# A change to a kernel

A Trainium2 kernel in Tile. Each change is traced through the code before it is run; then its result is given, and at the end why.

## The inputs

From the reference program:

~~~python
D_MODEL = 1024
BATCH = 1
SEQ = 1024
DEPTH = 2
GRID_W = 64
N_HEADS = 16
N_KV_HEADS = 4
HEAD_DIM = D_MODEL // N_HEADS
GROUP = N_HEADS // N_KV_HEADS
Q_BLOCK = 128
ROPE_THETA = 10000.0
ATTN_QKV = N_HEADS * HEAD_DIM + 2 * N_KV_HEADS * HEAD_DIM
GLA_HEADS = 4
GLA_DK = D_MODEL // 2 // GLA_HEADS
GLA_DV = D_MODEL // GLA_HEADS
GLA_QK = GLA_HEADS * GLA_DK
GLA_V = GLA_HEADS * GLA_DV
GATE_RANK = 16
GATE_TAU = 16.0
GLA_CHUNK = 64
GLA_IN = 2 * GLA_QK + 2 * GLA_V + 2 * GATE_RANK
D_FF = 4 * D_MODEL
N_MIXERS = 2
N_ATTN = (DEPTH + 1) // 2
N_GLA = DEPTH // 2
EPS = 1e-6
kernel_name = 'hybrid_gqa_axialrope_bigla_sqrelu'
_drawn_inputs = setup_inputs
def setup_inputs(seed: int = 0) -> dict:
    key = jax.random.key(seed)
    ks = jax.random.split(key, 16)
    nrm = lambda k, shape, fan_in: jax.random.normal(k, shape, jnp.float32) * (fan_in ** -0.5)
    gain = lambda k, shape: 1.0 + 0.05 * jax.random.normal(k, shape, jnp.float32)
    return {
        'x': jax.random.normal(ks[0], (BATCH, SEQ, D_MODEL), jnp.float32),
        'norm_mix': gain(ks[1], (DEPTH, D_MODEL)),
        'norm_mlp': gain(ks[2], (DEPTH, D_MODEL)),
        'attn_w_qkv': nrm(ks[3], (N_ATTN, D_MODEL, ATTN_QKV), D_MODEL),
        'attn_q_norm': gain(ks[4], (N_ATTN, HEAD_DIM)),
        'attn_k_norm': gain(ks[5], (N_ATTN, HEAD_DIM)),
        'attn_w_o': nrm(ks[6], (N_ATTN, N_HEADS * HEAD_DIM, D_MODEL), N_HEADS * HEAD_DIM),
        'gla_w_in': nrm(ks[7], (N_GLA, D_MODEL, GLA_IN), D_MODEL),
        'gla_w_gate_up': nrm(ks[8], (N_GLA, 2, GATE_RANK, GLA_QK), GATE_RANK),
        'gla_b_gate': 0.1 * jax.random.normal(ks[9], (N_GLA, 2, GLA_QK), jnp.float32),
        'gla_out_norm': gain(ks[10], (N_GLA, GLA_DV)),
        'gla_w_o': nrm(ks[11], (N_GLA, GLA_V, D_MODEL), GLA_V),
        'mlp_w_in': nrm(ks[12], (DEPTH, D_MODEL, D_FF), D_MODEL),
        'mlp_w_out': nrm(ks[13], (DEPTH, D_FF, D_MODEL), D_FF),
        'final_norm': gain(ks[14], (D_MODEL,)),
    }
def setup_inputs(seed=0):
    import zlib
    import numpy as np
    out = dict(_drawn_inputs(seed))
    spreads = {}
    factors = {'attn_q_norm': 8.0, 'attn_k_norm': 8.0, 'gla_b_gate': 3.001, 'gla_out_norm': 2.938}
    for name, (base, spread) in spreads.items():
        noise = np.random.default_rng([zlib.crc32(name.encode()), seed]).standard_normal(out[name].shape)
        drawn = base * np.exp(spread * noise) if base else spread * noise
        out[name] = __import__('jax').numpy.asarray(drawn.astype(out[name].dtype))
    for name, factor in factors.items():
        out[name] = (out[name] * factor).astype(out[name].dtype)
    return out
~~~

## The kernel

This version passes the check below. Parts that the changes do not touch are left out, as marked.

~~~python
# ... lines 1 to 5 stand in the diff
from concourse.masks import make_identity
F32 = mybir.dt.float32
F32R = mybir.dt.float32r
AF = mybir.ActivationFunctionType
ALU = mybir.AluOpType
AX = mybir.AxisListType
PSUM = bass.MemoryType.PSUM
DRAM = bass.MemoryType.DRAM
P = 128
D = 1024
S = 1024
KT = D // P
HN = S // 2
HALF = (slice(0, HN), slice(HN, S))
# ... lines 20 to 26 stand in the diff
C_MIX0, C_MLP0, C_MIX1, C_MLP1, C_FIN, C_QA, C_QB, C_KA, C_KB, C_OUT, NCOL = 0, 8, 16, 24, 32, 40, 41, 42, 43, 44, 46
def trunk_kernel(tc, xT, wqk, wv, wo, win0, wout0, gqk, gv, gvz, gr, gate, gwo, win1, wout1, cols, rope, cmat, yT):
    nc = tc.nc
    def pool_of(stack, name, bufs=1, side=None):
# ... lines 31 to 40 stand in the diff
        colt = const.tile([P, NCOL], F32, name="colt")
        nc.sync.dma_start(out=colt, in_=cols)
        gneg = const.tile([P, NCOL], F32, name="gneg")
        nc.vector.tensor_scalar_mul(gneg, colt, -0.5)
        ident = const.tile([P, P], F32, name="ident")
        make_identity(nc, ident)
        ones_f = const.tile([P, P], F32, name="ones_f")
        nc.vector.memset(ones_f, 1.0)
        ones = const.tile([P, P], F32R, name="ones")
        nc.scalar.copy(out=ones, in_=ones_f)
        epst = const.tile([P, 1], F32, name="epst")
        nc.vector.memset(epst, EPS)
        PS_BUFS = {"a": 4, "b": 2, "c": 2}
        def bank(tag):
            return psum.tile([P, HN], F32, tag=tag, name="ps_" + tag, bufs=PS_BUFS[tag])
        def split(hi, lo, src, leng=None):
# ... lines 57 to 63 stand in the diff
            wl = pl.tile([P, D], F32R, tag=tag + "l", name=tag + "l")
            split(wh[:, :n], wl[:, :n], raw[:, :n])
            return wh, wl
        def mm3(ps, wh, wl, xh, xl, start, stop):
            nc.tensor.matmul(ps, wh, xh, start=start, stop=False)
            nc.tensor.matmul(ps, wh, xl, start=False, stop=False)
            nc.tensor.matmul(ps, wl, xh, start=False, stop=stop)
        def proj(tag, w, x, half):
            ps = bank(tag)
            for k in range(KT):
                ks = slice(k * P, k * P + P)
                mm3(ps, w[0][:, ks], w[1][:, ks], x[0][k][half], x[1][k][half], k == 0, k == KT - 1)
            return ps
        def halves(n):
# ... lines 78 to 87 stand in the diff
            nc.vector.scalar_tensor_tensor(out=out, in0=t, scalar=-3.0, in1=r0, op0=ALU.add, op1=ALU.mult)
            return out
        class SumSquares:
# ... lines 91 to 110 stand in the diff
            def rms(self, n, out=None):
                return newton(self.total(ones), n, out)
        def gain_split(h, g, xh, xl, k, half, sums=None):
            xh[k][half] = big.tile([P, HN], F32R, tag="hi", name="xh")
            xl[k][half] = big.tile([P, HN], F32R, tag="lo", name="xl")
            gk = colt[:, g + k : g + k + 1]
            nc.scalar.activation(out=xh[k][half], in_=h, func=AF.Copy, scale=gk)
            if sums:
                sums.add(h)
            nc.vector.scalar_tensor_tensor(out=xl[k][half], in0=h, scalar=gk, in1=xh[k][half].bitcast(F32), op0=ALU.mult, op1=ALU.subtract)
        def by_token(r, half, rt):
            ps = bank("c")
            for i in range(4):
                nc.tensor.transpose(ps[:, i * P : i * P + P], r[:, i * P : i * P + P], ident)
            nc.scalar.activation(out=rt[:, half * 4 : half * 4 + 4], in_=ps.rearrange("p (a b) -> p a b", b=P)[:, :, 0], func=AF.Copy, scale=-0.5)
# ... lines 126 to 131 stand in the diff
            xh, xl, xr = halves(KT), halves(KT), halves(KT)
            rx = pool.tile([P, 2, HN], F32, name="rx")
            rx2 = pool.tile([P, 2, HN], F32, name="rx2")
            rt = const.tile([P, NCH], F32, name="rt")
            xstack = at.enter_context(ExitStack())
            xpool = pool_of(xstack, "xpool", 16)
            wk = [load_w(wqk[8])]
            for half in range(2):
                for k in range(KT):
                    xr[k][half] = xpool.tile([P, HN], F32, tag="xr", name="xr")
                    nc.sync.dma_start(out=xr[k][half], in_=xT[k][:, HALF[half]])
                if half == 0:
                    wk.append(load_w(wqk[9]))
            for half in range(2):
                for k in range(KT):
# ... lines 147 to 150 left out
            def x_squares(half):
                for k in range(KT):
                    xsums[half].add(xr[k][half], xr[k][half])
                xsums[half].parts(*[pool.tile([P, HN], F32R, tag=f"qo{2 * half + i}", name="xsq") for i in range(2)])
# ... lines 155 to 187 left out
            def load_q(h):
# ... lines 189 to 191 left out
                src, rows = q_dram[h // 4], slice((h % 4) * 32, (h % 4) * 32 + 32)
# ... lines 193 to 203 left out
            def max_end(h):
# ... lines 205 to 208 left out
                row = sp.tile([8, P], F32R, tag="row", name="row")
# ... lines 210 to 212 left out
            blk_f = pool.tile([P, HN], F32, tag="t2", name="blk_f")[:, :P]
            nc.sync.dma_start(out=blk_f, in_=rope[:, 2 * S :])
            nc.scalar.copy(out=blk, in_=blk_f)
            def qk_tile(t, w=None):
                w = w or [load_w(wqk[2 * t]), load_w(wqk[2 * t + 1])]
                ga, gb = (C_KA, C_KB) if t == 4 else (C_QA, C_QB)
                for half in range(2):
# ... lines 220 to 223 left out
                    sums = SumSquares(nc.vector)
# ... lines 225 to 237 left out
            def products(half, a, b):
                cc, ss = tabs[:, 0, HALF[half]], tabs[:, 1, HALF[half]]
                out = []
                for i, (u, v, op) in enumerate(((a, b, ALU.subtract), (b, a, ALU.add))):
                    t1 = pool.tile([P, HN], F32, tag=f"t1{i}", name="t1", bufs=2)
                    t2 = pool.tile([P, HN], F32, tag="t2", name="t2")
# ... lines 244 to 248 left out
            def rotate(t, half, sums, ab, out):
                sl = HALF[half]
# ... lines 251 to 254 left out
                for i, t1 in enumerate(out):
                    nc.vector.scalar_tensor_tensor(out=t1, in0=t1, scalar=(0.25 if t == 4 else 0.03125), in1=r, op0=ALU.mult, op1=ALU.mult)
                    hi = pool.tile([P, HN], F32R, tag=f"qo{i}", name="qoh")
                    lo = pool.tile([P, HN], F32R, tag=f"qo{2 + i}", name="qol")
                    split(hi, lo, t1)
                    dst = kv_dram if t == 4 else q_dram[t]
                    nc.sync.dma_start(out=dst[i, :, sl], in_=hi.bitcast(F32))
                    nc.sync.dma_start(out=dst[2 + i, :, sl], in_=lo.bitcast(F32))
            def v_tiles():
                for c in range(NCH):
                    if c == 1:
                        rope_end()
                        ph0.close()
# ... lines 268 to 270 left out
                        if i == 15:
                            max_end(0)
                    ps = bank("a")
                    half, cs = c // 4, slice((c % 4) * P, (c % 4) * P + P)
                    for k in range(KT):
# ... lines 276 to 282 stand in the diff
                        nc.scalar.copy(out=va[:, c, i, ::2], in_=vf)
                        nc.gpsimd.tensor_tensor(out=vb[:, c, i, ::2], in0=vf, in1=va[:, c, i, ::2].bitcast(F32), op=ALU.subtract)
            qk_tile(4, wk)
            qk_tile(0, wq)
            fill = ones_f[:, None, :64].to_broadcast([P, NCH * 2, 64])
# ... lines 288 to 295 left out
            oh, ol = halves(KT), halves(KT)
            pp = pool_of(at, "pp", 4)
            qps.append(pool_of(at, "qp2", 2))
            queue = []
            def scores(h, half, c):
                g, cs, sl = h // 4, slice(c * P, c * P + P), HALF[half]
# ... lines 302 to 305 left out
                phh = pp.tile([P, HN], F32R, tag="ph", name="ph")
                pll = pp.tile([P, HN], F32R, tag="pl", name="pl")
# ... lines 308 to 313 left out
                (nc.vector if c % 2 == 0 else nc.gpsimd).tensor_tensor(out=pll, in0=p, in1=phh.bitcast(F32), op=ALU.subtract)
                queue.append((h, half, c, phh, pll))
            def values():
                h, half, c, phh, pll = queue.pop(0)
                g = h // 4
                if c == 0:
                    out_bank[0] = bank("c")
                po = out_bank[0]
                two = slice(g % 2, g % 2 + 2)
                mm3(po, va[:, c, g // 2, two].rearrange("p a d -> p (a d)"), vb[:, c, g // 2, two].rearrange("p a d -> p (a d)"),
                    phh, pll, c == 0, c == NCH - 1)
                if c < NCH - 1:
                    return
                if h % 2 == 0:
# ... lines 328 to 335 stand in the diff
                nc.scalar.activation(out=r0[srow], in_=r0[srow], func=AF.Exp, scale=-1.0)
                nc.vector.tensor_tensor(out=tt[srow], in0=po[srow], in1=r0[srow], op=ALU.mult)
                nc.vector.scalar_tensor_tensor(out=tt[orow], in0=tt[srow], scalar=-2.0, in1=r0[srow], op0=ALU.add, op1=ALU.mult)
                nc.vector.scalar_tensor_tensor(out=r0[orow], in0=po[orow], scalar=-1.0, in1=tt[orow], op0=ALU.mult, op1=ALU.mult)
                rows = bot if h % 2 else top_
                nc.scalar.copy(out=dst_h[rows], in_=r0[orow])
                src = r0
                if rows != orow:
                    nc.scalar.copy(out=tt[rows], in_=r0[orow])
                    src = tt
                nc.vector.tensor_tensor(out=dst_l[rows], in0=src[rows], in1=dst_h[rows].bitcast(F32), op=ALU.subtract)
            out_bank = [None]
            unit = 16
            for step in range(256):
                h = step // 16
                scores(h, step // 8 % 2, step % 8)
                while unit < min(256, step + LEAD):
# ... lines 353 to 360 left out
                    unit += 1
                if len(queue) > LAG:
                    values()
            while queue:
# ... lines 365 to 508 stand in the diff
            cm = gc.tile([P, 2 * P], F32, name="cm")
            nc.sync.dma_start(out=cm, in_=cmat)
            mask = cm[:, :P].bitcast(mybir.dt.uint32)
            diag = cm[:, P:]
            zt = gc.tile([98, S], F32R, name="zt")
            rt = gc.tile([P, NCH], F32, name="rt")
            nc.scalar.activation(out=zt[96:98].rearrange("p (a b) -> p a b", b=P), in_=ones_f[96:98, None].to_broadcast([2, NCH, P]), func=AF.Copy)
            def log_sigmoid(ps, out=None):
                e = g2.tile([P, HN], F32, tag="ls_e", name="ls_e")
                nc.scalar.activation(out=e, in_=ps, func=AF.Abs)
                nc.scalar.activation(out=e, in_=e, func=AF.Exp, scale=-1.0)
                nc.scalar.activation(out=e, in_=e, func=AF.Ln, bias=1.0)
                o = e if out is None else out
                four = (lambda t: t.rearrange("p (a b) -> p a b", b=P)) if len(o.shape) > 2 else (lambda t: t)
                nc.vector.scalar_tensor_tensor(out=o, in0=four(ps), scalar=0.0, in1=four(e), op0=ALU.min, op1=ALU.subtract)
                return o
            def in_proj(hd, late=None):
                first = hd == 0
# ... lines 527 to 549 left out
                mid = g1.tile([P, 2, 2, NCH], F32, tag="mid", name="mid")
# ... lines 551 to 624 left out
            def sweep_back(qt, kt, lg, v):
# ... lines 626 to 629 left out
                lg, ex, mid = lg
# ... lines 631 to 642 left out
                def weights(c):
# ... lines 644 to 657 left out
                def states(c):
                    st = state[0]
                    if c < NCH - 1:
                        nc.vector.tensor_scalar(out=sb_[:, c], in0=st, scalar1=ex[:, 1, c, 2:3], scalar2=None, op0=ALU.mult)
                    if c > 0:
                        pk = bank("a")
                        nc.tensor.matmul(pk[:, :256], kns.pop(c), v[:, c], start=True, stop=True)
                        n = g2.tile([P, 256], F32, tag="st", name="st")
                        nc.scalar.activation(out=n, in_=pk[:, :256], func=AF.Copy, scale=ex[:, 1, c, 0:1])
                        if st is not None:
                            nc.vector.scalar_tensor_tensor(out=n, in0=st, scalar=ex[:, 1, c, 1:2], in1=n, op0=ALU.mult, op1=ALU.add)
                        state[0] = n
                for i in range(NCH + 2):
                    for lag, step in ((0, decays), (1, weights), (2, states)):
# ... lines 672 to 674 left out
            def gate_out(hd, half, sr, po):
                sl = HALF[half]
                sums = SumSquares(nc.vector)
                for e in range(2):
# ... lines 679 to 685 stand in the diff
                        k = 2 * hd + e
                        gh[k][half] = big.tile([P, HN], F32R, tag="hi", name="og")
# ... lines 688 to 695 stand in the diff
            def sweep_out(hd, v, sr, qe, am, sb_, kf, ex):
                late, state, sfs = None, [None], {}
                def states(c):
                    st = state[0]
                    if c < NCH - 1:
                        pk = bank("c")
                        nc.tensor.matmul(pk[:, :256], kf[:, c], v[:, c], start=True, stop=True)
                    if st is not None:
                        sf = sfs[c] = g2.tile([P, 256], F32, tag="sf", name="sf")
                        nc.vector.tensor_scalar(out=sf, in0=st, scalar1=ex[:, 0, c, 0:1], scalar2=None, op0=ALU.mult)
                    if c < NCH - 1:
                        n = g2.tile([P, 256], F32, tag="stf", name="stf")
                        nc.scalar.activation(out=n, in_=pk[:, :256], func=AF.Copy, scale=ex[:, 0, c, 2:3])
                        if st is not None:
# ... lines 710 to 712 left out
                for half in range(2):
# ... lines 714 to 728 left out
                    late = partial(gate_out, hd, half, sr, po)
                return late
            cur = in_proj(0)
            late = None
            gh, gl = halves(KT), halves(KT)
            for hd in range(4):
# ... lines 735 to 743 left out
                late = sweep_out(hd, v, sr, *core)
# ... lines 745 to 749 left out
def _layout(inp):
# ... lines 751 to 753 left out
    def tiles(w):
# ... lines 755 to 764 left out
        for part in (0, 16):
            cq.append(np.concatenate([(4 * t + j) * 64 + dim + part for j in range(4)]))
    for part in (0, 16):
# ... lines 768 to 808 left out
_OUT = (KT, P, S)
def kernel(**inputs):
# ... lines 811 to 817 left out
    for name, a in _layout(inputs).items():
        arrays[f"in_{name}_dram"] = a
        args.append(nc.dram_tensor(f"in_{name}_dram", a.shape, _mybir.dt.from_np(a.dtype), kind="ExternalInput").ap())
    args.append(nc.dram_tensor("out_dram", _OUT, F32, kind="ExternalOutput").ap())
# ... lines 822 to 825 left out
~~~

## The check

Each version is built for the chip and then run in the instruction-level simulator with its race detector on. The run must end, and the outputs must be finite and agree with the reference within bounds. A version can fail by a data race, a semaphore race, a deadlock, NaN or inf, wrong values, a read of memory that it has not written, or a refusal by the build. The simulator fills memory that was never written with NaN and refuses most reads of bytes that still belong to an earlier tile. Tile gives a tile its slot at its first write; tiles of one tag take their slots in the order in which the code first writes them, while other ready work may be reordered; a deadlock over slots is found when the kernel is built. The race detector takes semaphore waits and drains, with what follows from them, as order. Queue order serves between TensorE's matmuls and transposes, except in the row-tile case below; on another engine it does not order a compute instruction's write after an earlier compute instruction's read, whatever the distance. It also counts as data races, when nothing orders them, two engines on one PSUM bank and 32-partition quadrant, reads included; two matmuls from different row tiles of one tiling mode into one bank and quadrant; and two Pool instructions in which different Q7 cores both read or both write the same 16 partitions, the cores being counted from each operand's start partition. A wait on an engine's compute instruction covers its earlier compute instructions. Most reads of SBUF or PSUM bytes last written under another tensor's name are refused, padding included.

## Change 1, to the kernel above

~~~diff
--- before.py
+++ after.py
@@ -1,5 +1,6 @@
 from contextlib import ExitStack
 from functools import partial
+from types import SimpleNamespace
 import concourse.bass as bass
 import concourse.tile as tile
 from concourse import mybir
@@ -20,7 +21,7 @@
 EPS = 1e-6
 FF = 4096
 NFT = FF // P
-FG = 2
+NPAIR = NFT // 2
 NCH = S // P
 LEAD = 22
 LAG = 3
@@ -31,10 +32,9 @@
         return stack.enter_context(tc.tile_pool(name=name, bufs=bufs, side=side, reuse_waits="tile"))
     with ExitStack() as top:
         const = pool_of(top, "const")
-        wraw = pool_of(top, "wraw", 2)
+        env = SimpleNamespace()
         wpool = pool_of(top, "wpool", 3)
         big = pool_of(top, "big", 16)
-        tmp = pool_of(top, "tmp")
         psum = top.enter_context(tc.tile_pool(name="psum", bufs=1, space=PSUM))
         dram = top.enter_context(tc.tile_pool(name="dram", bufs=1, space=DRAM))
         nc.scalar.preload_act_table_set("natural_log_exp_and_others")
@@ -57,7 +57,7 @@
             nc.scalar.copy(out=hi, in_=src)
             (leng or nc.vector).tensor_tensor(out=lo, in0=src, in1=hi.bitcast(F32), op=ALU.subtract)
         def load_w(src, pool=None, tag="w", n=D):
-            raw = wraw.tile([P, D], F32, tag="raw", name="raw")
+            raw = env.raw.tile([P, D], F32, tag="raw", name="raw")
             nc.sync.dma_start(out=raw[:, :n], in_=src)
             pl = pool or wpool
             wh = pl.tile([P, D], F32R, tag=tag + "h", name=tag + "h")
@@ -78,10 +78,10 @@
             return [[None, None] for _ in range(n)]
         def newton(x, n, out=None):
             w = x.shape[-1]
-            r0 = tmp.tile([P, HN], F32, tag="rs_r", name="rs_r")[:, :w]
+            r0 = env.tmp.tile([P, HN], F32, tag="rs_r", name="rs_r")[:, :w]
             nc.scalar.activation(out=r0, in_=x, func=AF.Ln, bias=epst, scale=1.0 / n)
             nc.scalar.activation(out=r0, in_=r0, func=AF.Exp, scale=-0.5)
-            t = tmp.tile([P, HN], F32, tag="rs_t", name="rs_t")[:, :w]
+            t = env.tmp.tile([P, HN], F32, tag="rs_t", name="rs_t")[:, :w]
             nc.vector.scalar_tensor_tensor(out=t, in0=r0, scalar=1.0 / n, in1=r0, op0=ALU.mult, op1=ALU.mult)
             nc.vector.scalar_tensor_tensor(out=t, in0=x, scalar=n * EPS, in1=t, op0=ALU.add, op1=ALU.mult)
             out = t if out is None else out
@@ -91,20 +91,20 @@
             def __init__(self, eng):
                 self.eng, self.acc = eng, None
             def add(self, part, sq=None):
-                sq = sq or tmp.tile([P, HN], F32, tag="sq", name="sq", bufs=2)[:, : part.shape[-1]]
+                sq = sq or env.tmp.tile([P, HN], F32, tag="sq", name="sq", bufs=2)[:, : part.shape[-1]]
                 nc.scalar.activation(out=sq, in_=part, func=AF.Square)
                 if self.acc is not None:
                     self.eng.tensor_tensor(out=sq, in0=self.acc, in1=sq, op=ALU.add)
                 self.acc = sq
             def parts(self, ah=None, al=None):
-                ah = ah or tmp.tile([P, HN], F32R, tag="sqh", name="sqh")
-                al = al or tmp.tile([P, HN], F32R, tag="sql", name="sql")
+                ah = ah or env.tmp.tile([P, HN], F32R, tag="sqh", name="sqh")
+                al = al or env.tmp.tile([P, HN], F32R, tag="sql", name="sql")
                 split(ah, al, self.acc)
                 self.acc = ah, al
-            def total(self, mat):
+            def total(self, mat, tag="c"):
                 if not isinstance(self.acc, tuple):
                     self.parts()
-                ps = bank("c")
+                ps = bank(tag)
                 nc.tensor.matmul(ps, mat, self.acc[0], start=True, stop=False)
                 nc.tensor.matmul(ps, mat, self.acc[1], start=False, stop=True)
                 return ps
@@ -126,6 +126,7 @@
         kv_dram = dram.tile([4, P, S], F32, name="kv_dram")
         q_dram = [dram.tile([4, P, S], F32, name=f"q_dram{t}") for t in range(4)]
         with ExitStack() as at:
+            env.raw, env.tmp = pool_of(at, "wraw", 2), pool_of(at, "tmp")
             right = at.enter_context(ExitStack())
             ph0 = at.enter_context(ExitStack())
             pool = pool_of(ph0, "ph0")
@@ -276,7 +277,7 @@
                         ns = slice((k % 4) * 256, (k % 4) * 256 + 256)
                         mm3(ps[:, :256], xh[k][half][:, cs], xl[k][half][:, cs], wvv[k // 4][0][:, ns], wvv[k // 4][1][:, ns], k == 0, k == KT - 1)
                     pv = ps[:, :256].rearrange("p (a b d) -> p a b d", a=2, b=2)
-                    vft = tmp.tile([P, HN], F32, tag="sq", name="vf", bufs=2)
+                    vft = env.tmp.tile([P, HN], F32, tag="sq", name="vf", bufs=2)
                     for i in range(2):
                         vf = vft[:, i * P : i * P + P].rearrange("p (a d) -> p a d", a=2)
                         nc.scalar.activation(out=vf, in_=pv[:, i], func=AF.Copy, scale=rt[:, c : c + 1])
@@ -328,8 +329,8 @@
                     oh[h // 2][half] = big.tile([P, HN], F32R, tag="hi", name="oh")
                     ol[h // 2][half] = big.tile([P, HN], F32R, tag="lo", name="ol")
                 dst_h, dst_l = oh[h // 2][half], ol[h // 2][half]
-                r0 = tmp.tile([P, HN], F32, tag="rs_r", name="r0")
-                tt = tmp.tile([P, HN], F32, tag="rs_t", name="tt")
+                r0 = env.tmp.tile([P, HN], F32, tag="rs_r", name="r0")
+                tt = env.tmp.tile([P, HN], F32, tag="rs_t", name="tt")
                 top_, bot = slice(0, 64), slice(64, P)
                 orow, srow = (bot, top_) if g % 2 else (top_, bot)
                 nc.scalar.activation(out=r0[srow], in_=po[srow], func=AF.Ln)
@@ -365,144 +366,346 @@
                 values()
             right.close()
         h_dram = dram.tile([KT, P, S], F32, name="h_dram")
-        def finish(hidden, todo, ht, hid, wout, nn, pool):
-            f0 = NFT - 4
-            ws = []
-            while todo:
-                f, half = todo.pop(0)
-                hidden(f, half)
-                if half == 1 and f < NFT - 1:
-                    ws.append([[w[:, :HN], w[:, HN:]] for w in load_w(wout[f], pool, "v")])
-            raw = wraw.tile([P, D], F32, tag="raw", name="raw")
-            nc.sync.dma_start(out=raw, in_=wout[NFT - 1])
-            ws.append([[big.tile([P, HN], F32R, tag=tag, name="wb") for _ in range(2)] for tag in ("hi", "lo")])
-            for i in range(2):
-                split(ws[3][0][i], ws[3][1][i], raw[:, HALF[i]])
-            def norm(half, sl, sums, sq, eng):
+        def mm_into(ps, parts, start):
+            for i, (wh, wl, xh, xl) in enumerate(parts):
+                nc.tensor.matmul(ps, wh, xh, start=start and i == 0, stop=False, skip_group_check=not start)
+                nc.tensor.matmul(ps, wh, xl, start=False, stop=False, skip_group_check=not start)
+                nc.tensor.matmul(ps, wl, xh, start=False, stop=i == len(parts) - 1, skip_group_check=not start)
+        class Weights:
+            def __init__(self, block, pool):
+                self.block, self.pool = block, pool
+                self.raw = {}
+                for rc in ("11", "12", "21", "22"):
+                    self.load(rc)
+            def load(self, rc):
+                self.raw[rc] = t = self.pool.tile([P, D], F32, tag="raw", name="raw")
+                nc.sync.dma_start(out=t.rearrange("p (i n) -> p i n", i=2), in_=self.block(int(rc[0]) - 1, int(rc[1]) - 1))
+            def factor(self, p):
+                raw = self.raw
+                if p == "P6":
+                    a11, a12, a21, a22 = (raw.pop(k) for k in ("11", "12", "21", "22"))
+                    nc.vector.tensor_tensor(out=a22, in0=a21, in1=a22, op=ALU.add)
+                    nc.vector.tensor_tensor(out=a21, in0=a11, in1=a21, op=ALU.subtract)
+                    nc.vector.tensor_tensor(out=a11, in0=a22, in1=a11, op=ALU.subtract)
+                    nc.vector.tensor_tensor(out=a12, in0=a12, in1=a11, op=ALU.subtract)
+                    raw.update(S1=a22, S2=a11, S3=a21, S4=a12)
+                    self.load("22")
+                src = raw[{"P1": "11", "P2": "12", "P3": "S4", "P4": "22", "P5": "S1", "P6": "S2", "P7": "S3"}[p]]
+                wh = wpool.tile([P, D], F32R, tag="wh", name="wh")
+                wl = wpool.tile([P, D], F32R, tag="wl", name="wl")
+                split(wh, wl, src)
+                return wh, wl
+        def relu_sq(t, src):
+            nc.scalar.activation(out=t, in_=src, func=AF.Relu)
+            nc.scalar.activation(out=t, in_=t, func=AF.Square)
+        B11, B21, B22, T1, T2, T3, T4 = range(7)
+        RIGHT = {"P1": B11, "P2": B21, "P3": B22, "P4": T4, "P5": T1, "P6": T2, "P7": T3}
+        def mlp_in(win, x, hx, hid, hid_dram):
+            blocks = win.rearrange("(j i a) p (b n) -> j a b p i n", i=2, a=2, b=2)
+            ngr = NPAIR // 2
+            weights, factors, alpha, beta, tiles = {}, {}, {}, {}, {}
+            def begin(g):
+                if g < ngr:
+                    weights[g] = Weights(lambda r, c: blocks[g, r, c], env.raw)
+            def prep(g, p):
+                factors[g, p] = weights[g].factor(p)
+            def store(g, i, what, t):
+                nc.sync.dma_start(out=hid_dram[what, 2 * g + i], in_=t)
+            def tile_of(g, nm):
+                pl = hx if g < 2 and nm == "s1" else hid
+                return pl.tile([P, HN], F32, tag="hx", name=nm)
+            def run(g, p):
+                wh, wl = factors.pop((g, p))
+                xs = x[RIGHT[p]]
+                if p == "P1":
+                    alpha[g] = [bank("a") for _ in range(2)]
+                if p in ("P2", "P5"):
+                    beta[g] = [bank("b") for _ in range(2)]
+                for i in range(2):
+                    ps = (alpha if p in ("P1", "P6", "P7", "P4") else beta)[g][i]
+                    parts = []
+                    for k in range(4):
+                        ks = slice(i * HN + k * P, i * HN + k * P + P)
+                        parts.append((wh[:, ks], wl[:, ks], xs[0][k], xs[1][k]))
+                    mm_into(ps, parts, p in ("P1", "P2", "P5"))
+                    t = tiles.setdefault((g, i), {})
+                    if p in ("P1", "P6", "P5"):
+                        nm = {"P1": "s1", "P6": "s2", "P5": "s5"}[p]
+                        t[nm] = tile_of(g, nm)
+                        nc.scalar.copy(out=t[nm], in_=ps)
+                    elif p in ("P2", "P7", "P3"):
+                        c = t[{"P2": "s1", "P7": "s5", "P3": "s2"}[p]]
+                        nc.vector.tensor_tensor(out=c, in0=ps, in1=c, op=ALU.add)
+                        relu_sq(c, c)
+                        if p == "P2":
+                            store(g, i, B11, c)
+                        elif p == "P7":
+                            store(g, i, B22, c)
+                        else:
+                            h11, h22 = t["s1"], t["s5"]
+                            t1 = tile_of(g, "t1")
+                            nc.vector.tensor_tensor(out=t1, in0=c, in1=h11, op=ALU.subtract)
+                            store(g, i, T1, t1)
+                            t["t2"] = t2 = tile_of(g, "t2")
+                            nc.vector.tensor_tensor(out=t2, in0=h22, in1=t1, op=ALU.subtract)
+                            store(g, i, T2, t2)
+                            nc.vector.tensor_tensor(out=c, in0=h22, in1=c, op=ALU.subtract)
+                            store(g, i, T3, c)
+                    else:
+                        c = tile_of(g, "h21")
+                        relu_sq(c, ps)
+                        store(g, i, B21, c)
+                        t4 = tile_of(g, "t4")
+                        nc.vector.tensor_tensor(out=t4, in0=c, in1=t["t2"], op=ALU.subtract)
+                        store(g, i, T4, t4)
+            rest = ("P6", "P5", "P7", "P3", "P4")
+            steps = [(g, p) for g in (0, 1) for p in ("P1", "P2")] + [(g, p) for g in (0, 1) for p in rest]
+            steps += [(g, p) for g in range(2, ngr) for p in ("P1", "P2") + rest]
+            return steps, begin, prep, run
+        def mlp_out(wout, hid_dram, ht, raw2, hst, done):
+            blocks = wout.rearrange("(j i a) p (b n) -> j a b p i n", i=2, a=2, b=2)
+            ngr = NPAIR // 4
+            weights, factors, alpha, beta, loads = {}, {}, {}, {}, {}
+            def begin(g):
+                if g < ngr:
+                    for sub in range(2):
+                        weights[g, sub] = Weights(partial(lambda j, r, c: blocks[j, c, r], 2 * g + sub), raw2 if sub else env.raw)
+            def load(g, p, sub):
+                loads[g, p, sub] = t = hst.tile([P, 2, HN], F32, tag="hst", name="hst")
+                j = 4 * g + 2 * sub
+                nc.sync.dma_start(out=t, in_=hid_dram[RIGHT[p], j : j + 2].rearrange("i p n -> p i n"))
+            def prep(g, p, sub):
+                t = loads.pop((g, p, sub))
+                w = weights[g, sub].factor(p)
+                xs = []
+                for i in range(2):
+                    hi = big.tile([P, HN], F32R, tag="hi", name="hh")
+                    lo = big.tile([P, HN], F32R, tag="lo", name="hl")
+                    split(hi, lo, t[:, i])
+                    xs.append((hi, lo))
+                factors[g, p, sub] = w, xs
+            def parts(f, m, sl=slice(0, HN)):
+                (wh, wl), xs = f
+                out = []
+                for i in range(2):
+                    ms = slice(i * HN + m * P, i * HN + m * P + P)
+                    out.append((wh[:, ms], wl[:, ms], xs[i][0][:, sl], xs[i][1][:, sl]))
+                return out
+            DST = {"P1": (0, 0), "P2": (0, 0), "P6": (0, 1), "P7": (4, 1), "P4": (4, 0), "P5": (4, 1), "P3": (0, 1)}
+            LAST = {"P2": 0, "P4": 0, "P5": 1, "P3": 1}
+            def run(g, p, sub):
+                if p == "P1" and sub == 0:
+                    alpha[g] = [bank("a") for _ in range(4)]
+                if p in ("P2", "P5") and sub == 0:
+                    beta[g] = [bank("b" if m < 2 else "c") for m in range(4)]
+                chain = (alpha if p in ("P1", "P6", "P7", "P4") else beta)[g]
+                start = p in ("P1", "P2", "P5")
+                row, half = DST[p]
+                def drain(m, sl=slice(0, HN)):
+                    h = ht[row + m][half][:, sl]
+                    nc.vector.tensor_tensor(out=h, in0=chain[m][:, sl], in1=h, op=ALU.add)
+                f = factors[g, p, sub]
+                if g == ngr - 1 and p == "P3" and done.quarters:
+                    if sub == 0:
+                        return
+                    for q in range(2):
+                        sl = slice(q * 256, q * 256 + 256)
+                        for m in range(4):
+                            mm_into(chain[m][:, sl], parts(factors[g, p, 0], m, sl) + parts(f, m, sl), False)
+                            drain(m, sl)
+                            done(m, half, sl)
+                    return
+                for m in range(4):
+                    mm_into(chain[m], parts(f, m), start and sub == 0)
+                    if sub:
+                        drain(m)
+                        if g == ngr - 1 and p in LAST:
+                            done(row + m, half)
+            steps = [(g, p, sub) for g in range(ngr) for p in ("P1", "P2", "P6", "P7", "P4", "P5", "P3") for sub in range(2)]
+            return steps, begin, load, prep, run
+        class Finish:
+            quarters = True
+            def __init__(self, ht, pool):
+                self.ht, self.pool, self.late = ht, pool, None
+                self.sums = SumSquares(nc.gpsimd)
+                self.seg = {}
+            def norm(self, half, sl, ps, eng):
                 n = sl.stop - sl.start
-                if sq is None:
-                    ps = sums.total(ones)
-                else:
-                    ps = bank("c")[:, :n]
-                    nc.tensor.matmul(ps, ones_f, sums.acc, start=True, stop=False)
-                    nc.tensor.matmul(ps, ones_f, sq, start=False, stop=True)
                 ro = newton(ps, D, wpool.tile([P, HN], F32, tag="ro", name="ro", bufs=2)[:, :n])
                 per = HN // n
                 for k0 in range(0, KT, per):
-                    y = nn.tile([P, HN], F32, tag=("xn", "r2")[k0 // per % 2], name="y", bufs=2)
+                    y = self.pool.tile([P, HN], F32, tag="y", name="y", bufs=3)
                     for i in range(per):
                         k = k0 + i
-                        h = ht[k][half][:, sl]
+                        h = self.ht[k][half][:, sl]
+                        if eng is nc.vector:
+                            eng.scalar_tensor_tensor(out=y[:, i * n : i * n + n], in0=h, scalar=gneg[:, C_FIN + k : C_FIN + k + 1], in1=ro, op0=ALU.mult, op1=ALU.mult)
+                            continue
                         nc.scalar.activation(out=h, in_=h, func=AF.Copy, scale=gneg[:, C_FIN + k : C_FIN + k + 1])
-                        eng[k].tensor_tensor(out=y[:, i * n : i * n + n], in0=h, in1=ro, op=ALU.mult)
+                        eng.tensor_tensor(out=y[:, i * n : i * n + n], in0=h, in1=ro, op=ALU.mult)
                     o = slice(half * HN + sl.start, half * HN + sl.stop)
-                    y = y.rearrange("p (a n) -> p a n", a=per)
-                    for i in range(0, per, 1 if k0 == 0 else per):
-                        j = i + 1 if k0 == 0 else per
-                        nc.sync.dma_start(out=yT[k0 + i : k0 + j, :, o].rearrange("a p n -> p a n"), in_=y[:, i:j])
-            late = None
-            for half, a, b in ((0, 0, HN), (1, 0, HN // 2), (1, HN // 2, HN)):
-                sl = slice(a, b)
-                sums = SumSquares(nc.vector)
-                for m in range(KT):
-                    if late and m == 2:
-                        late()
-                    ms = slice(m % 4 * P, m % 4 * P + P)
-                    ps = bank("a" if m % 3 < 2 else "b")[:, : b - a]
-                    for i in range(4):
-                        mm3(ps, ws[i][0][m // 4][:, ms], ws[i][1][m // 4][:, ms], hid[f0 + i][0][half][:, sl], hid[f0 + i][1][half][:, sl], i == 0, i == 3)
-                    h = ht[m][half][:, sl]
-                    nc.vector.tensor_tensor(out=h, in0=ps, in1=h, op=ALU.add)
-                    sq = None
-                    if b - a == HN:
-                        sums.add(h)
-                    elif m < KT - 1:
-                        sums.add(h, nn.tile([P, HN // 2], F32, tag="s2", name="sq", bufs=4))
-                    else:
-                        sq = nn.tile([P, HN // 2], F32, tag="s2", name="sq", bufs=4)
-                        nc.scalar.activation(out=sq, in_=h, func=AF.Square)
-                late = partial(norm, half, sl, sums, sq, [nc.vector] * KT if b == HN and half else [nc.gpsimd] * KT)
-            late()
+                    nc.sync.dma_start(out=yT[k0 : k0 + per, :, o].rearrange("a p n -> p a n"), in_=y.rearrange("p (a n) -> p a n", a=per))
+            def square(self, m, half, sl):
+                sq = self.pool.tile([P, HN // 2], F32, tag="s2", name="sq", bufs=5)
+                nc.scalar.activation(out=sq, in_=self.ht[m][half][:, sl], func=AF.Square)
+                return sq
+            def __call__(self, m, half, sl=None):
+                if half == 0:
+                    self.sums.add(self.ht[m][0])
+                    if m == KT - 1:
+                        self.norm(0, slice(0, HN), self.sums.total(ones, "a"), nc.gpsimd)
+                    return
+                if m >= 4:
+                    for q in range(2):
+                        s = slice(q * 256, q * 256 + 256)
+                        sq = self.square(m, 1, s)
+                        if m > 4:
+                            nc.gpsimd.tensor_tensor(out=sq, in0=self.seg[q], in1=sq, op=ALU.add)
+                        self.seg[q] = sq
+                    return
+                q = sl.start // 256
+                sq = self.square(m, 1, sl)
+                if m < 3:
+                    nc.vector.tensor_tensor(out=sq, in0=self.seg[q], in1=sq, op=ALU.add)
+                    self.seg[q] = sq
+                    return
+                ps = bank("a")[:, :256]
+                nc.tensor.matmul(ps, ones_f, self.seg[q], start=True, stop=False)
+                nc.tensor.matmul(ps, ones_f, sq, start=False, stop=True)
+                self.norm(1, sl, ps, nc.vector)
+        class Next:
+            quarters = False
+            def __init__(self, ht):
+                self.ht = ht
+                self.x = halves(KT), halves(KT)
+                self.sums = [SumSquares(nc.gpsimd) for _ in range(2)]
+                self.ro = [None, None]
+            def __call__(self, m, half, sl=None):
+                h = self.ht[m][half]
+                gain_split(h, C_MIX1, *self.x, m, half, self.sums[half])
+                nc.sync.dma_start(out=h_dram[m][:, HALF[half]], in_=h)
+            def norm_of(self, half):
+                self.ro[half] = self.sums[half].rms(D, wpool.tile([P, HN], F32, tag="ro", name="ro", bufs=2))
         def layer_rest(w, src, o, gcol, win, wout, last):
+            hid_dram = dram.tile([7, NPAIR, P, HN], F32, name=f"hid_dram{last}")
+            hm_dram = dram.tile([KT, P, S], F32, name=f"hm_dram{last}")
             with ExitStack() as ph:
-                nn = pool_of(ph, "nn")
-                hp = pool_of(ph, "hp")
-                pool = pool_of(ph, "mlpp", 3)
+                env.raw = pool_of(ph, "mraw", 6)
+                with ExitStack() as one:
+                    hx = pool_of(one, "hx", 4, side="right")
+                    mid = one.enter_context(ExitStack())
+                    hp = pool_of(mid, "hp", side="right")
+                    scratch = mid.enter_context(ExitStack())
+                    env.tmp = pool_of(scratch, "tmpr", side="right")
+                    big2 = pool_of(one, "big2", 8)
+                    ht = halves(KT)
+                    x = [([None] * 4, [None] * 4) for _ in range(7)]
+                    r = [None, None]
+                    def xsplit(what, k, t, pool):
+                        x[what][0][k] = pool.tile([P, HN], F32R, tag="hi", name="xh")
+                        x[what][1][k] = pool.tile([P, HN], F32R, tag="lo", name="xl")
+                        split(x[what][0][k], x[what][1][k], t)
+                    def mid_norm(half, sums):
+                        r[half] = sums.rms(D, wpool.tile([P, HN], F32, tag="ro", name="rm", bufs=2))
+                    def normed(k, half):
+                        t = ht[k][half]
+                        nc.vector.scalar_tensor_tensor(out=t, in0=t, scalar=gneg[:, gcol + k : gcol + k + 1], in1=r[half], op0=ALU.mult, op1=ALU.mult)
+                        return t
+                    todo = []
+                    for half in range(2):
+                        sums = SumSquares(nc.vector if half else nc.gpsimd)
+                        for m in range(KT):
+                            if half and m == 2:
+                                mid_norm(0, first)
+                                todo = list(range(KT))
+                            wm = load_w(w[m])
+                            xr = hx.tile([P, HN], F32, tag="hx", name="xr")
+                            nc.sync.dma_start(out=xr, in_=src[m][:, HALF[half]])
+                            ps = proj("b" if m % 4 == 0 else "a", wm, o, half)
+                            h = ht[m][half] = hp.tile([P, HN], F32, name=f"h{m}_{half}")
+                            nc.vector.tensor_tensor(out=h, in0=ps, in1=xr, op=ALU.add)
+                            sums.add(h)
+                            nc.sync.dma_start(out=hm_dram[m][:, HALF[half]], in_=h)
+                            for _ in range(2):
+                                if todo:
+                                    k = todo.pop(0)
+                                    xsplit(B11 if k < 4 else B21, k % 4, normed(k, 0), big2)
+                        first = sums
+                    hid_pool = []
+                    steps, begin, prep, run = mlp_in(win, x, hx, SimpleNamespace(tile=lambda *a, **k: hid_pool[0].tile(*a, **k)), hid_dram)
+                    begin(0)
+                    weights_ahead = iter(steps)
+                    prep(*next(weights_ahead))
+                    prep(*next(weights_ahead))
+                    mid_norm(1, first)
+                    ramp = iter(steps)
+                    begin(1)
+                    for _ in range(2):
+                        run(*next(ramp))
+                    for k in range(4):
+                        b11, b21, b12, b22 = ht[k][0], ht[4 + k][0], normed(k, 1), normed(4 + k, 1)
+                        nc.vector.tensor_tensor(out=b11, in0=b12, in1=b11, op=ALU.subtract)
+                        t2 = env.tmp.tile([P, HN], F32, tag="sq", name="t2", bufs=2)
+                        nc.vector.tensor_tensor(out=t2, in0=b22, in1=b11, op=ALU.subtract)
+                        xsplit(T2, k, t2, big)
+                        nc.vector.tensor_tensor(out=b21, in0=b21, in1=t2, op=ALU.subtract)
+                    for _ in range(2):
+                        prep(*next(weights_ahead))
+                        run(*next(ramp))
+                    for k in range(4):
+                        xsplit(T1, k, ht[k][0], big)
+                    for k in range(4):
+                        nc.vector.tensor_tensor(out=ht[k][1], in0=ht[4 + k][1], in1=ht[k][1], op=ALU.subtract)
+                        xsplit(T3, k, ht[k][1], big)
+                    for k in range(4):
+                        xsplit(B22, k, ht[4 + k][1], big)
+                    scratch.close()
+                    big3 = pool_of(one, "big3", 4)
+                    for k in range(4):
+                        xsplit(T4, k, ht[4 + k][0], big3)
+                    mid.close()
+                    hid_pool.append(pool_of(one, "hid", 16, side="right"))
+                    prep(*next(weights_ahead))
+                    for g, p in ramp:
+                        ahead = next(weights_ahead, None)
+                        if ahead:
+                            prep(*ahead)
+                        if p == "P6":
+                            begin(g + 1) if g else None
+                        run(g, p)
+                env.tmp = pool_of(ph, "tmp2", side="right")
+                hst = pool_of(ph, "hst", 3)
+                raw2 = pool_of(ph, "raw2", 6)
+                hp = pool_of(ph, "hacc", side="right")
                 ht = halves(KT)
-                x = halves(KT), halves(KT)
-                rm = [None, None]
-                def mid_norm(half, sums):
-                    rm[half] = sums.rms(D, wpool.tile([P, HN], F32, tag="ro", name="rm", bufs=2))
-                late = None
                 for half in range(2):
-                    sums = SumSquares(nc.vector if half else nc.gpsimd)
                     for m in range(KT):
-                        if late and m == 4:
-                            mid_norm(*late)
-                        wm = load_w(w[m])
-                        xr = nn.tile([P, HN], F32, tag="xn", name="xr", bufs=2)
-                        nc.sync.dma_start(out=xr, in_=src[m][:, HALF[half]])
-                        ps = proj("b" if m % 4 == 0 else "a", wm, o, half)
-                        h = ht[m][half] = hp.tile([P, HN], F32, name=f"h{m}_{half}")
-                        nc.vector.tensor_tensor(out=h, in0=ps, in1=xr, op=ALU.add)
-                        gain_split(h, gcol, *x, m, half, sums)
-                    late = half, sums
-                w1, hid = {}, {}
-                def hidden(f, half):
-                    if half == 0:
-                        w1[f] = load_w(win[f])
-                        hid[f] = [[], []]
-                    if last and f == NFT - 1:
-                        for i, tag in enumerate(("hi", "lo")):
-                            hid[f][i].append(big.tile([P, HN], F32R, tag=tag, name="hb"))
-                    elif half == 0:
-                        both = [pool.tile([P, S], F32R, tag=t, name=t) for t in ("hh", "hl")]
-                        hid[f] = [[t[:, sl] for sl in HALF] for t in both]
-                    ps = proj("a", w1[f], x, half)
-                    r = nn.tile([P, HN], F32, tag="xn", name="r", bufs=2)
-                    nc.vector.scalar_tensor_tensor(out=r, in0=ps, scalar=0.0, in1=rm[half], op0=ALU.max, op1=ALU.mult)
-                    sq = nn.tile([P, HN], F32, tag="r2", name="r2", bufs=2)
-                    nc.scalar.activation(out=sq, in_=r, func=AF.Square, scale=0.5)
-                    split(hid[f][0][half], hid[f][1][half], sq)
-                todo = [(0, 0), (1, 0), (2, 0), (0, 1), (1, 1), (2, 1)] + [(f, half) for f in range(3, NFT) for half in range(2)]
-                groups, f0 = [FG] * 14 if last else [FG] * 13 + [3, 3], 0
-                for fg in groups:
-                    while todo and todo[0][0] < f0 + fg or (f0 + fg - 1, 1) in todo:
-                        if late and todo[0] == (0, 1):
-                            mid_norm(*late)
-                            late = None
-                        hidden(*todo.pop(0))
-                    ws = [load_w(wout[f], pool, "v") for f in range(f0, f0 + fg)]
-                    final = f0 + fg == NFT
-                    if final:
-                        xo, ro = (halves(KT), halves(KT)), [None, None]
-                    for half in range(2):
-                        sl = HALF[half]
-                        sums = SumSquares(nc.gpsimd)
-                        for m in range(KT):
-                            ms = slice(m * P, m * P + P)
-                            ps = bank("a" if final and m % 3 < 2 else "b")
-                            for i in range(fg):
-                                mm3(ps, ws[i][0][:, ms], ws[i][1][:, ms], hid[f0 + i][0][half], hid[f0 + i][1][half], i == 0, i == fg - 1)
-                            h = ht[m][half]
-                            nc.vector.tensor_tensor(out=h, in0=ps, in1=h, op=ALU.add)
-                            if final:
-                                gain_split(h, C_MIX1, *xo, m, half, sums)
-                                nc.sync.dma_start(out=h_dram[m][:, sl], in_=h)
-                        if final and half == 0:
-                            sums.parts()
-                        early, late = late, sums
-                        def norm_of(half, sums):
-                            ro[half] = sums.rms(D, wpool.tile([P, HN], F32, tag="ro", name="ro", bufs=2))
-                    f0 += fg
+                        ht[m][half] = hp.tile([P, HN], F32, name=f"h{m}_{half}")
+                done = Finish(ht, pool_of(ph, "fin", side="right")) if last else Next(ht)
+                steps, begin, load, prep, run = mlp_out(wout, hid_dram, ht, raw2, hst, done)
+                begin(0)
+                for st in steps[:2]:
+                    load(*st)
+                for row, half in ((0, 0), (0, 1), (4, 1), (4, 0)):
+                    for m in range(row, row + 4):
+                        nc.sync.dma_start(out=ht[m][half], in_=hm_dram[m][:, HALF[half]])
+                prep(*steps[0])
+                for n, st in enumerate(steps):
+                    if n + 2 < len(steps):
+                        load(*steps[n + 2])
+                    if n + 1 < len(steps):
+                        prep(*steps[n + 1])
+                    if st[1:] == ("P6", 0):
+                        begin(st[0] + 1)
+                    run(*st)
                 if last:
-                    finish(hidden, todo, ht, hid, wout, nn, pool)
                     return
-                return xo, ro, [partial(norm_of, 0, early), partial(norm_of, 1, late)]
+                return done.x, done.ro, [partial(done.norm_of, half) for half in range(2)]
         x, rg, norms = layer_rest(wo, xT, (oh, ol), C_MLP0, win0, wout0, False)
         og_dram = dram.tile([2, KT, P, S], F32, name="og_dram")
         with ExitStack() as ph:
             xh, xl = x
+            env.raw, env.tmp = pool_of(ph, "wraw", 2), pool_of(ph, "tmp")
             g1 = pool_of(ph, "g1")
             gc = pool_of(ph, "gc")
             g2 = pool_of(ph, "g2", 2)
@@ -679,7 +882,7 @@
                     sums.add(po[e])
                 r = sums.rms(256)
                 for e in range(2):
-                    y = tmp.tile([P, HN], F32, tag="sq", name="y", bufs=2)
+                    y = env.tmp.tile([P, HN], F32, tag="sq", name="y", bufs=2)
                     nc.vector.scalar_tensor_tensor(out=y, in0=po[e], scalar=gneg[:, C_OUT + e : C_OUT + e + 1], in1=r, op0=ALU.mult, op1=ALU.mult)
                     nc.vector.tensor_tensor(out=y, in0=y, in1=sr[e][:, sl], op=ALU.mult)
                     if hd == 3:
@@ -688,8 +891,8 @@
                         gl[k][half] = big.tile([P, HN], F32R, tag="lo", name="og")
                         split(gh[k][half], gl[k][half], y)
                         continue
-                    yh = tmp.tile([P, HN], F32R, tag="sqh", name="yh")
-                    yl = tmp.tile([P, HN], F32R, tag="sql", name="yl")
+                    yh = env.tmp.tile([P, HN], F32R, tag="sqh", name="yh")
+                    yl = env.tmp.tile([P, HN], F32R, tag="sql", name="yl")
                     split(yh, yl, y)
                     nc.sync.dma_start(out=og_dram[0, 2 * hd + e, :, sl], in_=yh.bitcast(F32))
                     nc.sync.dma_start(out=og_dram[1, 2 * hd + e, :, sl], in_=yl.bitcast(F32))
~~~

### Trace

1. The diff in order.
 - Import of `SimpleNamespace`; `FG` becomes `NPAIR = 16`.
 - Top-level `wraw` and `tmp` become `env.raw` and `env.tmp`, opened per phase. `load_w`, `newton`, `SumSquares`, `v_tiles`, `values` and `gate_out` follow.
 - `total` takes a bank tag.
 - The old `finish` and FG-grouped MLP become a seven-product scheme: `Weights`, `mlp_in`, `mlp_out`, `Finish`, `Next`. New pools are `mraw`, `hx`, `tmpr`, `big2`, `big3`, `hid`, `tmp2`, `hst`, `raw2`, `hacc`, `fin`. New DRAM tiles are `hid_dram` and `hm_dram`.
 - The GLA phase opens its own `wraw` and `tmp`.

2. Is the algebra right? In `factor`, a22 = A21+A22 = S1, a21 = A11-A21 = S3, a11 = S1-A11 = S2, and a12 = A12-S2 = S4. P1 and P2 are split from the raw blocks before P6 overwrites them, and block 22 is reloaded for P4. On the right side, T1 = b12-b11, T2 = b22-T1, T3 = b22-b12, and T4 is stored as b21-T2, so P4 is added. Alpha holds P1, then P1+P6, then +P7, then +P4 = C21. Beta holds P2, then afresh P5, then P5+P3. C11 = s1+P2, C22 = s5+U3 and C12 = s2+P5+P3. All match.

3. Are the indices right? `win` splits f = 4j+2i+a. A pair is stored at `2 * g + i`, g 0..7, so 0..15. `mlp_out` loads `j = 4 * g + 2 * sub`: 0, 2, ..., 14, two pairs each, with weights j' = 2g+sub. These agree. Swapping to `blocks[j, c, r]` gives output rows by b and contraction by a. The norm factor is gneg (-0.5 gain) times r (-2/rms), so the sign closes; plain Relu and Square then replace the old 0.5 scale.

4. Does accumulation after `stop=True` survive? Each chain owns its bank, and its first matmul has `start`. The Trainium skill (PSUM) says a synchronised read of a partial sum is allowed and `last_mm` has no effect. Later matmuls without `first_mm` add where bits are set. The quarter writes use columns already written. This closes.

5. Raw slots in `mlp_in`: 6, with `begin(0)` and `begin(1)` asking 8. Group 1's 11 and 12 take slots 5 and 6; its 21 takes the slot of group 0's S2 after P6, its 22 that of S1 after P5, and the reload that of S3 after P7. P4 comes later, so nothing waits in a circle. `hid`: at most 14 tiles per group in 16 slots. In `mlp_out`, each of the two raw pools holds 4 plus a reload; S2, S3 and the reload free the slots for the next group.

6. `big` with `Next`: before P3 sub 1 of the last group, 12 "hi" slots are held by outputs and 4 by P3 factors. Sub 0 frees 2 after its four banks; the m = 3 matmul does not depend on the m = 2 gain, so sub 1 frees 2 more. This closes.

7. First-phase space. const: colt and gneg 192 each, three 512 tiles, epst 32, rt 32 = 1,984. wpool: 24,576 + ro 4,096 = 28,672. big: 65,536. Base 96,192. Then mraw 24,576, hx 8,192, hp 32,768, tmpr 12,288, big2 32,768: total 206,784. After `scratch.close()` and big3 (16,384): 210,880. The limit is 224 KiB less 16 KiB = 212,992 by the Trainium skill (SBUF). The old last layer sums to 210,880 too (wraw 8,192, tmp 12,288, nn 12,288, hp 32,768, mlpp 49,152), consistent with the limit.

8. Second-phase space, last layer, all pools open together. Base 96,192; mraw 24,576 gives 120,768; hst 3 × 4,096 gives 133,056; raw2 24,576 gives 157,632; hacc 32,768 gives 190,400. tmp2: does `Finish` use every tag? `self.sums.add` takes "sq" (4,096), `total` takes sqh and sql (4,096), and `newton` takes rs_r and rs_t (4,096): 12,288, giving 202,688. fin: "y" `bufs=3` is 6,144 and "s2" `bufs=5` is 5,120: 213,952. That is 960 bytes above 212,992. No pool closes before `fin` opens, and the first layer has no `fin`. Only the left-out construction of `nc` could alter the scratch size.

9. Lifetime in `Next`: its sums take "sq" from `tmp2`, two slots. After P4 half 0's accumulator holds one. Half 1's first square takes the other, and its second square needs a third slot while the first is still its own accumulator. The old code called `sums.parts()` at half 0 to free this; that call is gone. The only remaining reader is `norm_of`, called after `layer_rest` returns, when `ExitStack` has closed `tmp2`. So either an accumulator of a closed pool is read, or the slots stall unless that later read is hoisted. This is a second fault at the build stage or just after.

10. `Finish` otherwise: half 0 completes at row 7 under P4, the "a" banks free as P4 drains, and half 1 rows 4..7 finish under P5 before rows 0..3 under P3. GpSimd operands are all SBUF. Nothing here fails.

11. Weighing: the algebra, indices, PSUM chains and most slots close. The overflow of step 8 holds on every schedule; step 9's closed-pool accumulator is also serious, as a builder refusal or a slot deadlock. The forecast is that the build refuses the kernel for space, with the "sq" deadlock as the alternative.

Verdict before the run: the build refuses it (chance of passing: 14 in 100).

### Result

The version was refused by the build.

~~~text
ValueError: Not enough space for pool "fin" with 11 kb per partition, max_allocated=0 in MemoryType.SB. There was 9.90625 kb per partition left
  Pool allocated at kernel.py:32
  line 1026, in kernel: trunk_kernel(tc, *args)
  line 33, in trunk_kernel: with ExitStack() as top:
~~~

## Trying a fix

Step 8 found it: "fin" asks 6,144 + 5,120 bytes, the message's 11 kb, with 9.90625 kb left; one "y" slot fewer makes 9 kb. Step 9's slip is mended too: `Next` must reduce both sums while "tmp2" is open, before later squares need their slots.

~~~diff
--- before.py
+++ after.py
@@ -535,5 +535,5 @@
                 per = HN // n
                 for k0 in range(0, KT, per):
-                    y = self.pool.tile([P, HN], F32, tag="y", name="y", bufs=3)
+                    y = self.pool.tile([P, HN], F32, tag="y", name="y", bufs=2)
                     for i in range(per):
                         k = k0 + i
@@ -585,6 +585,8 @@
                 gain_split(h, C_MIX1, *self.x, m, half, self.sums[half])
                 nc.sync.dma_start(out=h_dram[m][:, HALF[half]], in_=h)
+                if m == (3 if half else KT - 1):
+                    self.norm_of(half)
             def norm_of(self, half):
-                self.ro[half] = self.sums[half].rms(D, wpool.tile([P, HN], F32, tag="ro", name="ro", bufs=2))
+                self.ro[half] = newton(self.sums[half].total(ones, "a"), D, wpool.tile([P, HN], F32, tag="ro", name="ro", bufs=2))
         def layer_rest(w, src, o, gcol, win, wout, last):
             hid_dram = dram.tile([7, NPAIR, P, HN], F32, name=f"hid_dram{last}")
@@ -701,5 +703,5 @@
                 if last:
                     return
-                return done.x, done.ro, [partial(done.norm_of, half) for half in range(2)]
+                return done.x, done.ro, [lambda: None] * 2
         x, rg, norms = layer_rest(wo, xT, (oh, ol), C_MLP0, win0, wout0, False)
         og_dram = dram.tile([2, KT, P, S], F32, name="og_dram")
~~~

The pool "fin" now needs 9,216 of the 10,144 bytes left. Half 0 of `Next` is reduced after row 7 and half 1 after row 3, in drained "a" banks, so no accumulator outlives "tmp2", and the two "ro" tiles stay in `wpool`. The left-out `in_proj` likely only calls the two returned functions. The main risk is another slot deadlock or race in the large change that the space error hid. Chance of passing: 60 in 100.

The patched version passed the check.

The pass confirms that `fin` fits with two "y" slots, and the overflow is cured for the check; the patched version was not run on a chip. The try's "`Next` must reduce both sums while "tmp2" is open" is false: both sums may be read later. Those hunks were not tested alone, do not change the space that `fin` asks for and give up the deferred reductions. That `in_proj` only calls the two functions was a guess at left-out lines.

## Why change 1 failed

The deciding rule is that all pools open together must fit one partition, each with every tag at its size times `bufs`; the size table of the Trainium skill (SBUF) gives the usable space. Before the change, the last layer's output tiles took the "xn" and "r2" slots that `nn` already held for other work, so its end opened no further pool.

On a chip. The build refuses this version, so no program exists and nothing reaches a chip.

The trace in hindsight. Step 8 decided it. Its "960 bytes above 212,992" is false: the message leaves 10,144 bytes, so the excess is 1,120. The printed lines explain 10,304; the other 160 bytes are not visible, and adding them to step 7's 210,880 keeps that phase inside the limit.

Step 9's "This is a second fault" is false. Two "sq" slots and the deferred `norm_of` are no fault: the half-0 `parts()` split needs nothing from the later squares, so it is likely scheduled ahead of them, the case that the step itself left open. Step 11's "with the "sq" deadlock as the alternative" falls with it. The patched version reduces the sums earlier, so its pass does not show that mechanism. The pass supports the algebra, indices and PSUM chains of steps 2 to 4.

To carry over. When a rewrite opens a new pool last in a full phase, sum every pool open at that moment, all tags times `bufs`, in bytes: a third buffer on one output tag was enough to overflow here.
